# A change to a kernel

A Trainium2 kernel in Tile. Each change is traced through the code before it is run; then its result is given, and at the end why.

## The inputs

From the reference program:

~~~python
D_MODEL = 2048
BATCH = 1
SEQ = 256
DEPTH = 2
BRANCH_WIDTH = D_MODEL // 2
N_BRANCHES = 3
RET_HEADS = 4
RET_WIDTH = BRANCH_WIDTH
RET_HEAD_DIM = RET_WIDTH // RET_HEADS
RET_CHUNK = 128
RET_ROPE_BASE = 10000.0
POOL_WINDOWS = (2, 4, 8, 16)
POOL_GROUPS = len(POOL_WINDOWS)
POOL_WIDTH = BRANCH_WIDTH
POOL_GROUP_DIM = POOL_WIDTH // POOL_GROUPS
ATT_HEAD_DIM = 128
ATT_WIDTH = BRANCH_WIDTH
ATT_Q_HEADS = ATT_WIDTH // ATT_HEAD_DIM
ATT_KV_HEADS = ATT_Q_HEADS // 4
ATT_KV_WIDTH = ATT_KV_HEADS * ATT_HEAD_DIM
ATT_WINDOW = 128
ATT_BLOCK = 128
ROPE_THETA = 500000.0
ROPE_DIMS = ATT_HEAD_DIM // 4
RMS_EPS = 1e-6
NEG_BIG = -1e30
IN_SIZES = (RET_WIDTH, RET_WIDTH, RET_WIDTH, RET_WIDTH,
            POOL_WIDTH, POOL_WIDTH,
            ATT_WIDTH, ATT_KV_WIDTH, ATT_KV_WIDTH, ATT_WIDTH,
            N_BRANCHES * D_MODEL)
IN_WIDTH = sum(IN_SIZES)
kernel_name = "hybrid_retention_pool_swa_encoder"
_drawn_inputs = setup_inputs
def setup_inputs(seed: int = 0) -> dict:
    key = jax.random.key(seed)
    ks = jax.random.split(key, 14)
    f32 = jnp.float32
    D = D_MODEL
    nrm = jax.random.normal
    base = np.log(-np.log1p(-(2.0 ** (-5.0 - np.arange(RET_HEADS))))).astype(np.float32)
    base = jnp.asarray(base)[None, :]
    return {
        "x": nrm(ks[0], (BATCH, SEQ, D), f32),
        "norm_g": 1.0 + 0.02 * nrm(ks[1], (DEPTH, D), f32),
        "w_in": nrm(ks[2], (DEPTH, D, IN_WIDTH), f32) * (D ** -0.5),
        "ret_decay_fwd": base + 0.1 * nrm(ks[3], (DEPTH, RET_HEADS), f32),
        "ret_decay_bwd": base + 0.1 * nrm(ks[4], (DEPTH, RET_HEADS), f32),
        "pool_w": nrm(ks[5], (DEPTH, POOL_GROUPS, POOL_GROUP_DIM, POOL_GROUP_DIM), f32) * (POOL_GROUP_DIM ** -0.5),
        "pool_scale": 1.0 + 0.02 * nrm(ks[6], (DEPTH, POOL_WIDTH), f32),
        "attn_q_gain": 1.0 + 0.02 * nrm(ks[7], (DEPTH, ATT_HEAD_DIM), f32),
        "attn_k_gain": 1.0 + 0.02 * nrm(ks[8], (DEPTH, ATT_HEAD_DIM), f32),
        "attn_sink": 0.5 * nrm(ks[9], (DEPTH, ATT_Q_HEADS), f32),
        "w_ret": nrm(ks[10], (DEPTH, RET_WIDTH, D), f32) * (RET_WIDTH ** -0.5),
        "w_pool": nrm(ks[11], (DEPTH, POOL_WIDTH, D), f32) * (POOL_WIDTH ** -0.5),
        "w_att": nrm(ks[12], (DEPTH, ATT_WIDTH, D), f32) * (ATT_WIDTH ** -0.5),
        "w_out": nrm(ks[13], (DEPTH, D, D), f32) * (D ** -0.5),
    }
def setup_inputs(seed=0):
    import zlib
    import numpy as np
    out = dict(_drawn_inputs(seed))
    spreads = {}
    factors = {'pool_scale': 7.294, 'attn_q_gain': 8.0, 'attn_k_gain': 8.0, 'attn_sink': 8.0}
    for name, (base, spread) in spreads.items():
        noise = np.random.default_rng([zlib.crc32(name.encode()), seed]).standard_normal(out[name].shape)
        drawn = base * np.exp(spread * noise) if base else spread * noise
        out[name] = __import__('jax').numpy.asarray(drawn.astype(out[name].dtype))
    for name, factor in factors.items():
        out[name] = (out[name] * factor).astype(out[name].dtype)
    return out
~~~

## The kernel

This version passes the check below. Parts that the changes do not touch are left out, as marked.

~~~python
import math
from contextlib import ExitStack
import concourse.bass as bass
import concourse.tile as tile
from concourse import mybir
from concourse._compat import with_exitstack
from concourse.masks import make_identity
F32 = mybir.dt.float32
F32R = mybir.dt.float32r
AF = mybir.ActivationFunctionType
ALU = mybir.AluOpType
AX = mybir.AxisListType
PSUM = bass.MemoryType.PSUM
P = 128
S = 256
D = 2048
KD = D // P
DEPTH = 2
W = 1024
KW = W // P
RH = 4
RD = 256
AH = 8
AD = 128
EPS = 1e-6
NEG = -1e30
OFF = {"rq": 0, "rk": 1024, "rv": 2048, "rg": 3072, "pv": 4096, "pg": 5120, "aq": 6144, "akv": 7168, "ag": 7680, "mg": 8704}
POOL_W = (2, 4, 8, 16)
PAD = 8
N_SLOTS = 25
N_RAW, N_HI, N_LO = 4, 4, 3
N_WAKE = 9
def _plan():
    def n_tiles(name, l, c0, nk):
        return [(name, l, k2 * 256, c0, 2, 512) for k2 in range(nk // 2)]
    def t_tiles(l, c0):
        return [("w_in", l, k4 * 512, c0, 4, 256) for k4 in range(KD // 4)]
    plan = []
    for l in range(DEPTH):
        plan += n_tiles("w_in", l, OFF["akv"], KD)
        for j in range(2):
            plan += n_tiles("w_in", l, OFF["aq"] + j * 512, KD)
        for j in range(4):
            plan += t_tiles(l, OFF["ag"] + j * 256)
        for h in range(RH):
            plan += t_tiles(l, OFF["rq"] + h * RD) + t_tiles(l, OFF["rk"] + h * RD)
        for part in ("rv", "rg"):
            for j in range(2):
                plan += n_tiles("w_in", l, OFF[part] + j * 512, KD)
        for g in range(4):
            plan += t_tiles(l, OFF["pv"] + g * 256)
        for g in range(4):
            plan += t_tiles(l, OFF["pg"] + g * 256)
            if g == 2:
                plan.append(("pool_w", l, 0, 0, 4, 256))
        for b, name in ((2, "w_att"), (0, "w_ret"), (1, "w_pool")):
            for c in range(4):
                plan += n_tiles("w_in", l, OFF["mg"] + b * D + c * 512, KD)
                if b == 2 and c == 0:
                    plan.append(("pool_w", l, 512, 0, 4, 256))
                plan += n_tiles(name, l, c * 512, KW)
        for c in range(4):
            plan += n_tiles("w_out", l, c * 512, KD)
    return plan
class Side:
    def __init__(self):
        self.live = []
    def start(self, gen):
        task = Task(gen)
        self.live.append(task)
        return task
    def tick(self):
        for task in list(self.live):
            task.step()
            if task.done:
                self.live.remove(task)
class Task:
    def __init__(self, gen):
        self.gen, self.wait, self.value, self.done = gen, 0, None, False
    def step(self):
        self.wait -= 1
        if self.wait > 0:
            return
        try:
            self.wait = next(self.gen)
        except StopIteration as end:
            self.value, self.done = end.value, True
# ... lines 88 to 90 left out
def kernel_body(
# ... lines 92 to 101 left out
    attn_sink: bass.AP,
    c_rope: bass.AP,
    c_arope: bass.AP,
    c_mask: bass.AP,
# ... lines 106 to 108 left out
):
    nc = tc.nc
    cp = ctx.enter_context(tc.tile_pool(name="cp", bufs=1))
    wp = ctx.enter_context(tc.tile_pool(name="wp", bufs=1))
    sp = ctx.enter_context(tc.tile_pool(name="sp", bufs=1))
    ps_a = ctx.enter_context(tc.tile_pool(name="ps_a", bufs=2, space=PSUM))
    ps_m = ctx.enter_context(tc.tile_pool(name="ps_m", bufs=4, space=PSUM))
    uid = [0]
    def nm(s):
        uid[0] += 1
        return f"{s}_{uid[0]}"
    def slot(shape, dt, s):
        return sp.tile(shape, dt, tag="S", name=nm(s), bufs=N_SLOTS)
    def half(shape, s):
        return sp.tile(shape, F32, tag="S2", name=nm(s), bufs=7)
    def held(shape, s):
        return sp.tile(shape, F32, tag="G", name=nm(s), bufs=8)
    def tiny(shape, s):
        return sp.tile(shape, F32, tag="T", name=nm(s), bufs=24)
    def per_layer(shape, s):
        return cp.tile(shape, F32, tag=s, name=nm(s), bufs=1)
    def acc(s):
        return ps_a.tile([P, 2, 512], F32, tag="acc", name=nm(s))
    def mix(s):
        return ps_m.tile([P, 512], F32, tag="mix", name=nm(s))
    side = Side()
    start, tick = side.start, side.tick
    def need(task):
        if not isinstance(task, Task):
            return task
        if isinstance(task, First) and not task.done:
            task.step()
        while not task.done:
            tick()
        return task.value
    def until(task):
        while not task.done:
            yield 1
        return task.value
    plan = _plan()
    raws, his, los = [], [], []
    used = [0]
    def load_to(n):
        while len(raws) < min(n, len(plan)):
            i = len(raws)
            kk, w = plan[i][4:]
            raw = wp.tile([P, kk, w], F32, tag="raw", name=nm("raw"), bufs=N_RAW)
            if i == 0:
                for k in range(kk):
                    nc.sync.dma_start(out=raw[:, k], in_=weight_tiles[i][:, k * w:(k + 1) * w])
            else:
                nc.sync.dma_start(out=raw.rearrange("p k e -> p (k e)"), in_=weight_tiles[i])
            raws.append(raw)
    def hi_to(n):
        while len(his) < min(n, len(plan)):
            i = len(his)
            hi = wp.tile(list(raws[i].shape), F32R, tag="whi", name=nm("whi"), bufs=N_HI)
            if i == 0:
                for k in range(hi.shape[1]):
                    nc.vector.tensor_copy(hi[:, k], raws[i][:, k])
            else:
                nc.scalar.copy(hi, raws[i])
            his.append(hi)
    def lo_to(n):
        while len(los) < min(n, len(plan)):
            i = len(los)
            lo = wp.tile(list(raws[i].shape), F32R, tag="wlo", name=nm("wlo"), bufs=N_LO)
            if i == 0:
                for k in range(lo.shape[1]):
                    nc.vector.tensor_sub(lo[:, k], raws[i][:, k], his[i][:, k].bitcast(F32))
            else:
                nc.vector.tensor_sub(lo, raws[i], his[i].bitcast(F32))
            los.append(lo)
    def weights():
        i = used[0]
        used[0] += 1
        ahead = min(i, 1) if i < 6 else N_LO - 1
        hi_to(i + ahead + 1)
        lo_to(i + ahead + 1)
        load_to(len(los) + N_RAW)
        hi_to(i + ahead + (1 if ahead < N_LO - 1 else 2))
        return his[i], los[i]
    xa = cp.tile([P, 2, D], F32, name="xa")
    xr = x.rearrange("b (t p) d -> p (b t) d", p=P)
    def load_x(c0, n):
        nc.sync.dma_start(out=xa[:, :, c0:c0 + n], in_=xr[:, :, c0:c0 + n])
    ones = cp.tile([P, P], F32, name="ones")
    nc.vector.memset(ones, 1.0)
    cols = cp.tile([P, 48], F32, name="cols")
    xts = []
    def load_xt(n):
        while len(xts) < n:
            k2 = len(xts)
            xt = slot([P, 2, S], F32, "xt")
            (nc.scalar if 0 < k2 < 4 else nc.sync).dma_start(out=xt, in_=x_t[:, 2 * k2:2 * k2 + 2])
            xts.append(xt)
    nc.scalar.dma_start(out=cols, in_=columns)
    load_xt(1)
# ... lines 207 to 211 left out
    ident = cp.tile([P, P], F32, name="ident")
    make_identity(nc, ident)
    nhalf = cp.tile([P, 16], F32, name="nhalf")
    nc.vector.memset(nhalf, -0.5)
    def g_col(l, k):
        return cols[:, l * KD + k:l * KD + k + 1]
    def ps_col(l, k):
        return cols[:, 32 + l * KW + k:32 + l * KW + k + 1]
    rope = cp.tile([P, 2, S], F32, name="rope")
    arope = cp.tile([P, 2, 2, 32], F32, name="arope")
    mask = cp.tile([P, 2, S], F32, name="mask")
    inv = cp.tile([P, 4, S], F32, name="inv")
    gains = cp.tile([P, 2, DEPTH, AD], F32, name="gains")
    sink = cp.tile([P, DEPTH * AH], F32, name="sink")
    nsink = cp.tile([P, DEPTH * AH], F32, name="nsink")
    dec = cp.tile([P, 2, DEPTH * RH], F32, name="dec")
    lgd = cp.tile([P, 2, DEPTH * RH], F32, name="lgd")
    def rest_task():
        yield 3
        for c in range(4):
            load_x(c * 512, 512)
            yield 1
        nc.sync.dma_start(out=gains[:, 0], in_=attn_q_gain.partition_broadcast(P))
        nc.sync.dma_start(out=gains[:, 1], in_=attn_k_gain.partition_broadcast(P))
        yield 1
        nc.sync.dma_start(out=rope, in_=c_rope)
        yield 1
        nc.sync.dma_start(out=arope, in_=c_arope)
        nc.sync.dma_start(out=mask, in_=c_mask)
        nc.sync.dma_start(out=sink, in_=attn_sink.rearrange("l h -> (l h)").partition_broadcast(P))
        yield 2
        nc.sync.dma_start(out=dec[:, 0], in_=ret_decay_fwd.rearrange("l h -> (l h)").partition_broadcast(P))
        nc.sync.dma_start(out=dec[:, 1], in_=ret_decay_bwd.rearrange("l h -> (l h)").partition_broadcast(P))
        nc.sync.dma_start(out=inv, in_=c_inv.partition_broadcast(P))
        yield 8
        nc.vector.tensor_scalar(nsink, sink, -1.0, None, ALU.mult)
    def split(dst_hi, dst_lo, src, scale=None):
        if scale is None:
            nc.scalar.copy(dst_hi, src)
            nc.vector.tensor_sub(dst_lo, src, dst_hi.bitcast(F32))
        else:
            nc.scalar.activation(dst_hi, src, AF.Copy, scale=scale)
            nc.vector.scalar_tensor_tensor(dst_lo, src, scale, dst_hi.bitcast(F32), ALU.mult, ALU.subtract)
    def gemm_n(act, nk, early=False):
        pt = [mix("pn0"), mix("pn1")] if early else acc("pn")
        n2 = nk // 2
        kept = []
        def products(k2, a2, hi, lo, t):
            ts = slice(t * P, (t + 1) * P)
            order = [(kk, ai, w) for kk in range(2) for ai, w in ((0, hi), (0, lo), (1, hi))]
            if k2 == 0:
                order.sort(key=lambda o: o[2] is lo)
            for n, (kk, ai, w) in enumerate(order):
                nc.tensor.matmul(pt[t] if early else pt[:, t, :], lhsT=a2[:, kk, ai, ts], rhs=w[:, kk], start=k2 == 0 and n == 0, stop=k2 == n2 - 1 and n == 5)
        def first_products(a2, hi, lo):
            for ai, w in ((0, hi), (1, hi), (0, lo)):
                for kk in range(2):
                    for t in range(2):
                        nc.tensor.matmul(pt[:, t, :], lhsT=a2[:, kk, ai, t * P:(t + 1) * P], rhs=w[:, kk], start=ai == 0 and w is hi and kk == 0, stop=False)
        for k2 in range(n2):
            if used[0] == 0:
                hi_to(1)
                a2 = need(act[0])
                hi, lo = weights()
                need(act[1])
                first_products(a2, hi, lo)
                tick()
                continue
            a2 = need(act[k2])
            hi, lo = weights()
            if k2 + 1 < n2 and isinstance(act[k2 + 1], First):
                need(act[k2 + 1])
            products(k2, a2, hi, lo, 0)
            if early and k2 >= n2 - 2:
                kept.append((k2, a2, hi, lo, 1))
            else:
                products(k2, a2, hi, lo, 1)
            if k2 + 1 < n2:
                tick()
        for args in kept:
            products(*args)
        return pt
    def gemm_t(act):
        pt = acc("pt")
        for k4 in range(KD // 4):
            hi, lo = weights()
            for kk in range(4):
                k = k4 * 4 + kk
                a = need(act[k // 2])[:, k % 2]
                for e in range(2):
                    es = slice(e * P, (e + 1) * P)
                    def big(start, stop):
                        nc.tensor.matmul(pt[:, e, :], lhsT=hi[:, kk, es], rhs=a.rearrange("p h n -> p (h n)"), start=start, stop=stop)
                    def small():
                        nc.tensor.matmul(pt[:, e, 0:S], lhsT=lo[:, kk, es], rhs=a[:, 0, :], start=False, stop=False)
                    if k == 0:
                        big(True, False)
# ... lines 309 to 315 left out
    def summed(pt):
        b = half([P, 2, S], "tb")
        nc.scalar.copy(b, pt[:, :, S:2 * S])
        yield 1
        s = half([P, 2, S], "ts")
        nc.vector.tensor_add(s, pt[:, :, 0:S], b)
        return s, b
    def transposed(blocks, s):
        pt = mix(s)
        for i, b in enumerate(blocks):
            nc.tensor.transpose(pt[:, i * P:(i + 1) * P], b, ident)
        return pt
    def mm3(ps, a, b, first, last):
        nc.tensor.matmul(ps, lhsT=a[0], rhs=b[0], start=first, stop=False)
        nc.tensor.matmul(ps, lhsT=a[0], rhs=b[1], start=False, stop=False)
        nc.tensor.matmul(ps, lhsT=a[1], rhs=b[0], start=False, stop=last)
    def split_t(pt, s):
        o = slot([P, 2, 2, S], F32R, s)
        split(o[:, :, 0, :], o[:, :, 1, :], pt.rearrange("p (i n) -> p i n", i=2))
        return o
    def rsqrt(dst, src, n):
        nc.gpsimd.tensor_tensor(out=dst, in0=src, in1=nhalf[:, 0:n], op=ALU.pow)
    def ht_turn(k2):
        return transposed([xa[:, t, (k2 * 2 + i) * P:(k2 * 2 + i + 1) * P] for i in range(2) for t in range(2)], "pht")
    def ht_split(l, k2, pt):
        ht = slot([P, 2, 2, S], F32R, "ht")
        for i in range(2):
            nc.scalar.activation(ht[:, i, 0, :], pt[:, i * S:(i + 1) * S], AF.Copy, scale=g_col(l, k2 * 2 + i))
        for i in range(2):
            nc.vector.scalar_tensor_tensor(ht[:, i, 1, :], pt[:, i * S:(i + 1) * S], g_col(l, k2 * 2 + i), ht[:, i, 0, :].bitcast(F32), ALU.mult, ALU.subtract)
        return ht
    def stats(ss, c, ts=(0, 1)):
        for t in ts:
            junk = half([P, 512], "junk")
            nc.scalar.activation(junk, xa[:, t, c * 512:(c + 1) * 512], AF.Square, accum_out=ss[:, t, c:c + 1])
    def first_ht(k2):
        return ht_split(0, k2, xts[k2].rearrange("p k n -> p (k n)"))
        yield
    def scales_task(ss):
        yield 1
        st = tiny([P, 2], "st")
        nc.vector.reduce_sum(st, ss, axis=AX.X)
        ms = tiny([P, 2], "ms")
        nc.vector.tensor_scalar(ms, st, 1.0 / D, EPS, ALU.mult, ALU.add)
        rstd = per_layer([P, 2], "rstd")
        rsqrt(rstd, ms, 2)
        yield 1
        rs2 = per_layer([P, 2], "rs2")
        nc.vector.tensor_tensor(rs2, rstd, rstd, ALU.mult)
        nc.vector.tensor_scalar(rs2, rs2, 1.0 / AD, None, ALU.mult)
        dgs = []
        for t in range(2):
            dg = half([P, P], "dg")
            nc.vector.tensor_scalar(dg, ident, rstd[:, t:t + 1], None, ALU.mult)
            dgs.append(dg)
        tok.update(rstd=rstd, rs2=rs2)
        yield 1
        prb = mix("prb")
        for t in range(2):
            nc.tensor.matmul(prb[:, t * P:(t + 1) * P], lhsT=ones, rhs=dgs[t], start=True, stop=True)
        yield 1
        rbc = per_layer([P, S], "rbc")
        nc.vector.tensor_copy(rbc, prb[:, 0:S])
        rrope = per_layer([P, 2, S], "rrope")
        nc.vector.tensor_tensor(rrope, rope, rbc[:, None, :].to_broadcast([P, 2, S]), ALU.mult)
        tok.update(rbc=rbc, rrope=rrope)
    tok = {}
    def first_scales(ss):
        yield 5
        for c in range(4):
            stats(ss, c)
            if c < 3:
                yield 1
        return (yield from scales_task(ss))
    def wake():
        junk = tiny([P, 2], "junk0")
        nc.scalar.activation(junk, ones[:, 0:2], AF.Copy, scale=ones[:, 0:1])
        pw = mix("pw")
        for i in range(N_WAKE):
            nc.tensor.matmul(pw[:, 0:P], lhsT=ones, rhs=ones, start=True, stop=True)
    ht = [First(first_ht(k2)) for k2 in range(KD // 2)]
# ... lines 397 to 399 left out
    for l in range(DEPTH):
        def sc(t):
            return tok["rstd"][:, t:t + 1]
        def gate_task(pt):
            s, sg = yield from summed(pt)
            nc.vector.tensor_tensor(s, s, tok["rbc"][:, None, :].to_broadcast([P, 2, S]), ALU.mult)
            nc.scalar.activation(sg, s, AF.Sigmoid)
            yield 1
            o = held([P, 2, S], "silu")
            nc.vector.tensor_tensor(o, s, sg, ALU.mult)
            return o
        def qk_task(pt, nh, which):
            sq = slot([P, 2, nh, AD], F32, "sq")
            src = pt[:, :, 0:nh * AD]
# ... lines 414 to 445 left out
        def kv_task(pt):
            while "rs2" not in tok:
                yield 1
            av = slot([P, 2, 2, 2 * AD], F32R, "av")
            for t in range(2):
                split(av[:, t, 0, :], av[:, t, 1, :], pt[:, t, 2 * AD:4 * AD], sc(t))
            return av
# ... lines 453 to 459 left out
        aq = []
# ... lines 461 to 489 left out
        scale = AD ** -0.5
        def attend_task(h, ut):
            yield 1 + 5 * h
            yield from until(agt[3])
# ... lines 494 to 533 left out
        def rot_task(pt):
            s, b = yield from summed(pt)
            ta = half([P, 2, S], "ta")
            nc.vector.tensor_tensor(ta, s, tok["rrope"][:, 0:1, :].to_broadcast([P, 2, S]), ALU.mult)
            nc.vector.tensor_tensor(b, s, tok["rrope"][:, 1:2, :].to_broadcast([P, 2, S]), ALU.mult)
            yield 1
            nc.vector.tensor_tensor(ta[:, 0], ta[:, 0], b[:, 1], ALU.subtract)
            nc.vector.tensor_tensor(ta[:, 1], ta[:, 1], b[:, 0], ALU.add)
            o = slot([P, 2, 2, S], F32R, "rot")
            split(o[:, :, 0, :], o[:, :, 1, :], ta)
            return o
# ... lines 545 to 560 left out
        ut_att = []
        attention = [start(attend_task(h, ut_att)) for h in range(AH)]
        scts = []
        for h in range(RH):
# ... lines 565 to 568 left out
            scts.append(start(scores_task(h, qt, kt)))
        def rv_task(pt, outs):
            yield 1
            for t in range(2):
                v = slot([P, 2, 512], F32R, "rv")
                split(v[:, 0], v[:, 1], pt[:, t], sc(t))
                outs.append(v)
# ... lines 576 to 579 left out
        for task in attention:
            need(task)
        def rg_task(pt):
            sgs = []
            for t in range(2):
                sg = half([P, 512], "sgr")
                nc.scalar.activation(sg, pt[:, t], AF.Sigmoid, scale=sc(t))
                sgs.append(sg)
            yield 1
            g = slot([P, 2, 512], F32, "rg")
            for t in range(2):
                nc.vector.scalar_tensor_tensor(g[:, t], pt[:, t], sc(t), sgs[t], ALU.mult, ALU.mult)
            return g
        def retain_task(h, rg_t):
            yield 1 + 2 * (h % 2)
            yield from until(rv_t)
            sct = yield from until(scts[h])
            rg = yield from until(rg_t)
            pro = mix("pro")
            hs = slice((h % 2) * RD, (h % 2 + 1) * RD)
            for nt in range(2):
                ns = slice(nt * P, (nt + 1) * P)
                for mt in range(2):
                    v = rv[(h // 2) * 2 + mt]
                    mm3(pro[:, nt * S:(nt + 1) * S], (sct[:, mt, 0, ns], sct[:, mt, 1, ns]), (v[:, 0, hs], v[:, 1, hs]), mt == 0, mt == 1)
            yield 1
            s2 = tiny([P, 2], "s2")
            for nt in range(2):
                junk = half([P, S], "junk2")
                nc.scalar.activation(junk, pro[:, nt * S:(nt + 1) * S], AF.Square, accum_out=s2[:, nt:nt + 1])
            yield 1
            m2 = tiny([P, 2], "m2")
            nc.vector.tensor_scalar(m2, s2, 1.0 / RD, EPS * RD, ALU.mult, ALU.add)
            rr = tiny([P, 2], "rr")
            rsqrt(rr, m2, 2)
            yield 1
            u = half([P, 2, S], "ur")
            for nt in range(2):
                nc.vector.scalar_tensor_tensor(u[:, nt], pro[:, nt * S:(nt + 1) * S], rr[:, nt:nt + 1], rg[:, nt, hs], ALU.mult, ALU.mult)
            yield 1
            pu = transposed([u[:, nt, i * P:(i + 1) * P] for i in range(2) for nt in range(2)], "pu")
            yield 1
            return split_t(pu, "utr")
        ut_ret = []
        for j in range(2):
            rg_t = start(rg_task(gemm_n(ht, KD)))
            tick()
            ut_ret += [start(retain_task(2 * j + i, rg_t)) for i in range(2)]
        def pooled_task(g, pt):
            s, _ = yield from summed(pt)
            yield 1
            L = S + 2 * PAD
            u = slot([P, 2, L], F32, "up")
            nc.vector.memset(u[:, :, 0:PAD], 0.0)
            nc.vector.memset(u[:, :, PAD + S:L], 0.0)
            nc.vector.tensor_tensor(u[:, :, PAD:PAD + S], s, tok["rbc"][:, None, :].to_broadcast([P, 2, S]), ALU.mult)
            cur = u
            a, b = 0, L
            d = 0
            for i in range(g + 1):
                nx = slot([P, 2, L], F32, "win")
                if i == 0:
                    a += 1
                    nc.vector.tensor_tensor(nx[:, :, a:b], cur[:, :, a:b], cur[:, :, a - 1:b - 1], ALU.add)
                    d = 1
                else:
                    a += d
                    b -= d
                    nc.vector.tensor_tensor(nx[:, :, a:b], cur[:, :, a - d:b - d], cur[:, :, a + d:b + d], ALU.add)
                    d *= 2
                cur = nx
                if i % 2 == 0:
                    yield 1
            m = half([P, 2, S], "pm")
            nc.vector.tensor_tensor(m, cur[:, :, PAD:PAD + S], inv[:, g:g + 1, :].to_broadcast([P, 2, S]), ALU.mult)
            nc.vector.tensor_tensor(m, m, u[:, :, PAD:PAD + S], ALU.subtract)
            o = slot([P, 2, 2, S], F32R, "pt")
            nc.scalar.copy(o[:, :, 0, :], m)
            yield 1
            nc.vector.tensor_sub(o[:, :, 1, :], m, o[:, :, 0, :].bitcast(F32))
            return o
        def pool_out_task(g, py):
            yield 1
            y = half([P, 2, S], "y")
            for e in range(2):
                nc.vector.scalar_tensor_tensor(y[:, e], py[:, e * S:(e + 1) * S], ps_col(l, 2 * g + e), pgt[g].value[:, e], ALU.mult, ALU.mult)
            ut = slot([P, 2, 2, S], F32R, "utp")
            nc.scalar.copy(ut[:, :, 0, :], y)
            yield 1
            nc.vector.tensor_sub(ut[:, :, 1, :], y, ut[:, :, 0, :].bitcast(F32))
            return ut
        def pool_out(g2):
            hi, lo = weights()
            tasks = []
            for gi in range(2):
                g = 2 * g2 + gi
                p = need(pools[g])
                py = mix("py")
                for e in range(2):
                    es = slice(e * P, (e + 1) * P)
                    for dt in range(2):
                        r = gi * 2 + dt
                        mm3(py[:, e * S:(e + 1) * S], (hi[:, r, es], lo[:, r, es]), (p[:, dt, 0, :], p[:, dt, 1, :]), dt == 0, dt == 1)
                need(pgt[g])
                tasks.append(start(pool_out_task(g, py)))
            tick()
            return tasks
        pools, pgt, ut_pool = [], [], []
        for g in range(4):
            pools.append(start(pooled_task(g, gemm_t(ht))))
            tick()
        for g in range(4):
            pgt.append(start(gate_task(gemm_t(ht))))
            tick()
            if g == 2:
                ut_pool += pool_out(0)
        def merge_task(b, c, pt, gs):
            yield 1
            if b == 0:
                m = slot([P, 2, 512], F32, "mrg")
                merged.append(m)
                for t in range(2):
                    nc.vector.tensor_tensor(m[:, t], pt[:, t], gs[t], ALU.mult)
                return
            m = merged[c]
            for t in range(2):
                nc.vector.tensor_tensor(gs[t], pt[:, t], gs[t], ALU.mult)
                nc.vector.tensor_tensor(m[:, t], m[:, t], gs[t], ALU.add)
        def turn_task(c, j, merge_t):
            yield from until(merge_t)
            m = merged[c]
            yield 1 + j
            pm = transposed([m[:, t, (2 * j + i) * P:(2 * j + i + 1) * P] for i in range(2) for t in range(2)], "pmt")
            yield 1
            return split_t(pm, "mt")
        merged = []
        mt_tiles = []
        for b, ut in enumerate((ut_att, ut_ret, ut_pool)):
            for c in range(4):
                pt = gemm_n(ht, KD)
                gs = []
                for t in range(2):
                    g = half([P, 512], "mg")
                    nc.scalar.activation(g, pt[:, t], AF.Sigmoid, scale=sc(t))
                    gs.append(g)
                tick()
                if b == 0 and c == 0:
                    ut_pool += pool_out(1)
                merge_t = start(merge_task(b, c, gemm_n(ut, KW), gs))
                tick()
                if b == 2:
                    mt_tiles += [start(turn_task(c, j, merge_t)) for j in range(2)]
        last = l + 1 == DEPTH
        if not last:
            ss = per_layer([P, 2, 4], "ss")
        orr = out.rearrange("b (t p) d -> p (b t) d", p=P)
        def residual_task(c, pt):
            cs = slice(c * 512, (c + 1) * 512)
            yield 1
            for t in range(2):
                nc.vector.tensor_tensor(xa[:, t, cs], pt[:, t], xa[:, t, cs], ALU.add)
            stats(ss, c)
            return
        def next_ht(nl, k2, residual_t):
            yield from until(residual_t)
            yield 1 + k2 % 2
            pt = ht_turn(k2)
            yield 1
            return ht_split(nl, k2, pt)
        def next_scales(residual_t):
            yield from until(residual_t)
            tok.clear()
            return (yield from scales_task(ss))
        ht_next = []
        for c in range(4):
# ... lines 755 to 761 left out
            else:
                o = slot([P, 2, 512], F32, "o")
                cs = slice(c * 512, (c + 1) * 512)
                if c < 3:
                    for t in range(2):
                        nc.vector.tensor_tensor(o[:, t], pt[:, t], xa[:, t, cs], ALU.add)
                        nc.sync.dma_start(out=orr[:, t, cs], in_=o[:, t])
                    tick()
                    continue
                nc.vector.tensor_tensor(o[:, 0], pt[0], xa[:, 0, cs], ALU.add)
                nc.sync.dma_start(out=orr[:, 0, cs], in_=o[:, 0])
                for i, queue in enumerate((nc.scalar, nc.sync)):
                    js = slice(c * 512 + i * 256, c * 512 + (i + 1) * 256)
                    nc.vector.tensor_tensor(o[:, 1, i * 256:(i + 1) * 256], pt[1][:, i * 256:(i + 1) * 256], xa[:, 1, js], ALU.add)
                    queue.dma_start(out=orr[:, 1, js], in_=o[:, 1, i * 256:(i + 1) * 256])
                tick()
        ht = ht_next
def _laid_out(inputs):
    import numpy as np
    a = {name: np.asarray(v) for name, v in inputs.items()}
    x = a["x"]
    plan = _plan()
    tiles = np.empty((len(plan), P, 1024), np.float32)
    for i, (name, l, r0, c0, kk, w) in enumerate(plan):
        mat = a[name][l]
        if name == "pool_w":
            mat = mat.reshape(W, 256)
        tiles[i] = mat[r0:r0 + kk * P, c0:c0 + w].reshape(kk, P, w).transpose(1, 0, 2).reshape(P, kk * w)
    rows = np.concatenate([a["norm_g"].reshape(DEPTH * KD, P), a["pool_scale"].reshape(DEPTH * KW, P)])
    return {"x": x, "x_t": x[0].T.reshape(KD, P, S).transpose(1, 0, 2), "columns": rows.T, "weight_tiles": tiles,
            **{name: a[name] for name in ("ret_decay_fwd", "ret_decay_bwd", "attn_q_gain", "attn_k_gain", "attn_sink")}}
_OUTS = [((1, S, D), "float32")]
def _constants():
    import numpy as np
    f = np.float32
    n = np.arange(S, dtype=f)
    inv = (f(1.0) / (f(10000.0) ** np.linspace(0.0, 1.0, RD // 2, dtype=f))).astype(f)
    ang = (inv[:, None] * n[None, :]).astype(f).astype(np.float64)
    rope = np.stack([np.cos(ang), np.sin(ang)], axis=1).astype(f)
    ainv = (f(500000.0) ** (-np.arange(16, dtype=f) / f(16))).astype(f)
    aang = (n[:, None] * ainv[None, :]).astype(f).astype(np.float64)
    ar = np.stack([np.concatenate([t, t], axis=1) for t in (np.cos(aang), np.sin(aang))]).astype(f)
    arope = ar.reshape(2, 2, P, 32).transpose(2, 0, 1, 3)
    i = np.arange(S)
    diff = i[None, :] - i[:, None]
# ... lines 807 to 813 left out
def kernel(**inputs):
# ... lines 815 to 823 left out
    for name, a in given.items():
        a = _np.ascontiguousarray(a)
        arrays[f"in_{name}_dram"] = a
        args.append(nc.dram_tensor(f"in_{name}_dram", a.shape, _mybir.dt.from_np(a.dtype), kind="ExternalInput").ap())
    for i, (shape, dtype) in enumerate(_OUTS):
        dt = _mybir.dt.from_np(_np.dtype(dtype))
        args.append(nc.dram_tensor(f"out_{i}_dram", shape, dt, kind="ExternalOutput").ap())
# ... lines 831 to 836 left out
~~~

## The check

Each version is built for the chip and then run in the instruction-level simulator with its race detector on. The run must end, and the outputs must be finite and agree with the reference within bounds. A version can fail by a data race, a semaphore race, a deadlock, NaN or inf, wrong values, a read of memory that it has not written, or a refusal by the build. The simulator fills memory that was never written with NaN and refuses most reads of bytes that still belong to an earlier tile. Tile gives a tile its slot at its first write; tiles of one tag take their slots in the order in which the code first writes them, while other ready work may be reordered; a deadlock over slots is found when the kernel is built. The race detector takes semaphore waits and drains, with what follows from them, as order. Queue order serves between TensorE's matmuls and transposes, except in the row-tile case below; on another engine it does not order a compute instruction's write after an earlier compute instruction's read, whatever the distance. It also counts as data races, when nothing orders them, two engines on one PSUM bank and 32-partition quadrant, reads included; two matmuls from different row tiles of one tiling mode into one bank and quadrant; and two Pool instructions in which different Q7 cores both read or both write the same 16 partitions, the cores being counted from each operand's start partition. A wait on an engine's compute instruction covers its earlier compute instructions. Most reads of SBUF or PSUM bytes last written under another tensor's name are refused, padding included.

## Change 1, to the kernel above

~~~diff
--- before.py
+++ after.py
@@ -30,38 +30,71 @@
 N_SLOTS = 25
 N_RAW, N_HI, N_LO = 4, 4, 3
 N_WAKE = 9
+COMBOS_AT = 8
+MERGE_STD = (("mg", 2), ("mg", 3), ("mg", 0), ("w", 0), ("mg", 1), ("w", 1))
+BRANCHES = ((2, "w_att"), (0, "w_ret"), (1, "w_pool"))
+AFTER = {12: "P1", 14: "P2", 17: "Q5", 23: "P6", 26: "Q3", 29: "P7", 34: "Q4"}
 def _plan():
+    tiles, uses = [], []
+    def tile_no(name, l, rows, c0, w):
+        tiles.append((name, l, rows, c0, w))
+        return len(tiles) - 1
     def n_tiles(name, l, c0, nk):
-        return [(name, l, k2 * 256, c0, 2, 512) for k2 in range(nk // 2)]
+        return [(name, l, [k2 * 256, k2 * 256 + P], c0, 512) for k2 in range(nk // 2)]
     def t_tiles(l, c0):
-        return [("w_in", l, k4 * 512, c0, 4, 256) for k4 in range(KD // 4)]
-    plan = []
+        return [("w_in", l, [(k4 * 4 + i) * P for i in range(4)], c0, 256) for k4 in range(KD // 4)]
+    def use(ts):
+        uses.extend(("tile", tile_no(*t)) for t in ts)
+    def pool_tiles(l, g2):
+        use([("pool_w", l, [g2 * 512 + i * P for i in range(4)], 0, 256)])
+    def merge(l, b, name, late_pool):
+        quarter = {}
+        for i in range(2):
+            for j in range(2):
+                for q in range(2):
+                    quarter[i, j, q] = tile_no(name, l, [(4 * q + 2 * kk + i) * P for kk in range(2)], 1024 + 512 * j, 512)
+        n = 0
+        for what, c in MERGE_STD:
+            ts = n_tiles("w_in", l, OFF["mg"] + b * D + c * 512, KD) if what == "mg" else n_tiles(name, l, c * 512, KW)
+            for t in ts:
+                use([t])
+                n += 1
+                for q in range(2) if n in AFTER else ():
+                    stage = {"P1": 0, "Q5": 1, "P6": 2, "Q4": 3}
+                    prod = AFTER[n]
+                    if prod in stage:
+                        st = stage[prod]
+                        uses.append(("chain", (l, b, q), st, quarter[((0, 0), (0, 1), (1, 1), (1, 0))[st] + (q,)],
+                                     None if st == 3 else quarter[((0, 1), (1, 1), (1, 0))[st] + (q,)]))
+                    elif prod == "P7":
+                        uses.append(("sum", quarter[0, 1, q], quarter[1, 1, q]))
+                    else:
+                        uses.append(("tile", quarter[1, 0 if prod == "P2" else 1, q]))
+            if what == "mg" and c == 2 and late_pool:
+                pool_tiles(l, 1)
     for l in range(DEPTH):
-        plan += n_tiles("w_in", l, OFF["akv"], KD)
+        use(n_tiles("w_in", l, OFF["akv"], KD))
         for j in range(2):
-            plan += n_tiles("w_in", l, OFF["aq"] + j * 512, KD)
+            use(n_tiles("w_in", l, OFF["aq"] + j * 512, KD))
         for j in range(4):
-            plan += t_tiles(l, OFF["ag"] + j * 256)
+            use(t_tiles(l, OFF["ag"] + j * 256))
         for h in range(RH):
-            plan += t_tiles(l, OFF["rq"] + h * RD) + t_tiles(l, OFF["rk"] + h * RD)
+            use(t_tiles(l, OFF["rq"] + h * RD) + t_tiles(l, OFF["rk"] + h * RD))
         for part in ("rv", "rg"):
             for j in range(2):
-                plan += n_tiles("w_in", l, OFF[part] + j * 512, KD)
+                use(n_tiles("w_in", l, OFF[part] + j * 512, KD))
+        merge(l, *BRANCHES[0], False)
         for g in range(4):
-            plan += t_tiles(l, OFF["pv"] + g * 256)
+            use(t_tiles(l, OFF["pv"] + g * 256))
         for g in range(4):
-            plan += t_tiles(l, OFF["pg"] + g * 256)
+            use(t_tiles(l, OFF["pg"] + g * 256))
             if g == 2:
-                plan.append(("pool_w", l, 0, 0, 4, 256))
-        for b, name in ((2, "w_att"), (0, "w_ret"), (1, "w_pool")):
-            for c in range(4):
-                plan += n_tiles("w_in", l, OFF["mg"] + b * D + c * 512, KD)
-                if b == 2 and c == 0:
-                    plan.append(("pool_w", l, 512, 0, 4, 256))
-                plan += n_tiles(name, l, c * 512, KW)
+                pool_tiles(l, 0)
+        merge(l, *BRANCHES[1], True)
+        merge(l, *BRANCHES[2], False)
         for c in range(4):
-            plan += n_tiles("w_out", l, c * 512, KD)
-    return plan
+            use(n_tiles("w_out", l, c * 512, KD))
+    return tiles, uses
 class Side:
     def __init__(self):
         self.live = []
@@ -112,7 +145,7 @@
     wp = ctx.enter_context(tc.tile_pool(name="wp", bufs=1))
     sp = ctx.enter_context(tc.tile_pool(name="sp", bufs=1))
     ps_a = ctx.enter_context(tc.tile_pool(name="ps_a", bufs=2, space=PSUM))
-    ps_m = ctx.enter_context(tc.tile_pool(name="ps_m", bufs=4, space=PSUM))
+    ps_m = ctx.enter_context(tc.tile_pool(name="ps_m", bufs=1, space=PSUM))
     uid = [0]
     def nm(s):
         uid[0] += 1
@@ -129,8 +162,12 @@
         return cp.tile(shape, F32, tag=s, name=nm(s), bufs=1)
     def acc(s):
         return ps_a.tile([P, 2, 512], F32, tag="acc", name=nm(s))
+    ring = ["m0", "m1", "m2", "m3"]
+    def bank(tag, s):
+        return ps_m.tile([P, 512], F32, tag=tag, name=nm(s))
     def mix(s):
-        return ps_m.tile([P, 512], F32, tag="mix", name=nm(s))
+        ring.append(ring.pop(0))
+        return bank(ring[-1], s)
     side = Side()
     start, tick = side.start, side.tick
     def need(task):
@@ -145,22 +182,37 @@
         while not task.done:
             yield 1
         return task.value
-    plan = _plan()
+    tiles, uses = _plan()
     raws, his, los = [], [], []
     used = [0]
+    chains = {}
+    def tile_of(n):
+        _, _, rows, _, w = tiles[n]
+        return [P, len(rows), w], weight_tiles[n].rearrange("p (k e) -> p k e", k=len(rows))
     def load_to(n):
-        while len(raws) < min(n, len(plan)):
+        while len(raws) < min(n, len(uses)):
             i = len(raws)
-            kk, w = plan[i][4:]
-            raw = wp.tile([P, kk, w], F32, tag="raw", name=nm("raw"), bufs=N_RAW)
+            kind = uses[i][0]
+            if kind == "chain":
+                _, key, stage, no, _ = uses[i]
+                if stage == 0:
+                    shape, src = tile_of(no)
+                    chains[key] = slot(shape, F32, "chain")
+                    nc.sync.dma_start(out=chains[key], in_=src)
+                raws.append(chains[key])
+                continue
+            shape, src = tile_of(uses[i][1])
+            raw = wp.tile(shape, F32, tag="raw", name=nm("raw"), bufs=N_RAW)
             if i == 0:
-                for k in range(kk):
-                    nc.sync.dma_start(out=raw[:, k], in_=weight_tiles[i][:, k * w:(k + 1) * w])
+                for k in range(shape[1]):
+                    nc.sync.dma_start(out=raw[:, k], in_=src[:, k])
             else:
-                nc.sync.dma_start(out=raw.rearrange("p k e -> p (k e)"), in_=weight_tiles[i])
+                nc.sync.dma_start(out=raw, in_=src)
+            if kind == "sum":
+                nc.gpsimd.dma_start(out=raw, in_=tile_of(uses[i][2])[1], accum_op=ALU.add)
             raws.append(raw)
     def hi_to(n):
-        while len(his) < min(n, len(plan)):
+        while len(his) < min(n, len(uses)):
             i = len(his)
             hi = wp.tile(list(raws[i].shape), F32R, tag="whi", name=nm("whi"), bufs=N_HI)
             if i == 0:
@@ -170,7 +222,7 @@
                 nc.scalar.copy(hi, raws[i])
             his.append(hi)
     def lo_to(n):
-        while len(los) < min(n, len(plan)):
+        while len(los) < min(n, len(uses)):
             i = len(los)
             lo = wp.tile(list(raws[i].shape), F32R, tag="wlo", name=nm("wlo"), bufs=N_LO)
             if i == 0:
@@ -178,6 +230,8 @@
                     nc.vector.tensor_sub(lo[:, k], raws[i][:, k], his[i][:, k].bitcast(F32))
             else:
                 nc.vector.tensor_sub(lo, raws[i], his[i].bitcast(F32))
+            if uses[i][0] == "chain" and uses[i][4] is not None:
+                nc.gpsimd.dma_start(out=raws[i], in_=tile_of(uses[i][4])[1], accum_op=ALU.add)
             los.append(lo)
     def weights():
         i = used[0]
@@ -252,7 +306,7 @@
         else:
             nc.scalar.activation(dst_hi, src, AF.Copy, scale=scale)
             nc.vector.scalar_tensor_tensor(dst_lo, src, scale, dst_hi.bitcast(F32), ALU.mult, ALU.subtract)
-    def gemm_n(act, nk, early=False):
+    def gemm_n(act, nk, early=False, between=None):
         pt = [mix("pn0"), mix("pn1")] if early else acc("pn")
         n2 = nk // 2
         kept = []
@@ -286,6 +340,8 @@
                 kept.append((k2, a2, hi, lo, 1))
             else:
                 products(k2, a2, hi, lo, 1)
+            if between:
+                between()
             if k2 + 1 < n2:
                 tick()
         for args in kept:
@@ -625,6 +681,132 @@
             rg_t = start(rg_task(gemm_n(ht, KD)))
             tick()
             ut_ret += [start(retain_task(2 * j + i, rg_t)) for i in range(2)]
+        def add_merged(first, m, part, gate):
+            if first:
+                nc.vector.tensor_tensor(m, part, gate, ALU.mult)
+            else:
+                nc.vector.tensor_tensor(gate, part, gate, ALU.mult)
+                nc.vector.tensor_tensor(m, m, gate, ALU.add)
+        def merge_task(first, c, pt, gs):
+            yield 1
+            for t in range(2):
+                add_merged(first, merged[c][:, t], pt[:, t], gs[t])
+        def corner_task(first, c, t, gates, op, a, b):
+            yield 1
+            while c not in gates:
+                yield 1
+            g = gates[c][t]
+            if op is not None:
+                part = half([P, 512], "part")
+                nc.vector.tensor_tensor(part, a, b, op)
+            else:
+                part = a
+            add_merged(first, merged[c][:, t], part, g)
+        def combos_task(j, ut, outs):
+            yield 1 + 2 * j
+            u = ut[j]
+            u = (yield from until(u)) if isinstance(u, Task) else u
+            s = half([P, 2, S], "us")
+            nc.vector.tensor_tensor(s, u[:, :, 0, :].bitcast(F32), u[:, :, 1, :].bitcast(F32), ALU.add)
+            c = half([P, 4, P], "uc")
+            a11, a21, a12, a22 = s[:, 0, 0:P], s[:, 0, P:S], s[:, 1, 0:P], s[:, 1, P:S]
+            nc.vector.tensor_tensor(c[:, 0], a21, a22, ALU.subtract)
+            nc.vector.tensor_tensor(c[:, 1], c[:, 0], a11, ALU.subtract)
+            nc.vector.tensor_tensor(c[:, 2], a11, a21, ALU.subtract)
+            nc.vector.tensor_tensor(c[:, 3], a12, c[:, 1], ALU.add)
+            o = slot([P, 4, 2, P], F32R, "uo")
+            split(o[:, :, 0, :], o[:, :, 1, :], c)
+            return o
+        def turn_task(c, j, done):
+            for task in done:
+                yield from until(task)
+            m = merged[c]
+            yield 1 + j
+            pm = transposed([m[:, t, (2 * j + i) * P:(2 * j + i + 1) * P] for i in range(2) for t in range(2)], "pmt")
+            yield 1
+            return split_t(pm, "mt")
+        def merge_branch(which, ut, late_pool=None):
+            first, last = which == 0, which == 2
+            gates, combos, snaps, done = {}, [], {}, {}
+            state = {"n": 0}
+            ring[:] = ["m2", "m3"]
+            def snap(name, src):
+                snaps[name] = held([P, 512], name)
+                nc.scalar.copy(snaps[name], src)
+            def corner(c, t, op, a, b):
+                if c not in merged:
+                    merged[c] = slot([P, 2, 512], F32, "mrg")
+                done[c, t] = start(corner_task(first, c, t, gates, op, a, b))
+            def product(name):
+                if name == "P1":
+                    state["x"] = bank("m0", "px")
+                if name in ("P2", "Q5"):
+                    state["v"] = bank("m1", "pv")
+                acc_ = state["x"] if name in ("P1", "P6", "P7", "Q4") else state["v"]
+                fresh = name in ("P1", "P2", "Q5")
+                for q in range(2):
+                    hi, lo = weights()
+                    for kk in range(2):
+                        j = 2 * q + kk
+                        if name in ("P1", "P2", "Q4"):
+                            i, t = {"P1": (0, 0), "P2": (1, 0), "Q4": (1, 1)}[name]
+                            u = need(ut[j])
+                            a = [u[:, i, h, t * P:(t + 1) * P] for h in range(2)]
+                        else:
+                            u = need(combos[j])
+                            a = [u[:, ("Q5", "P6", "P7", "Q3").index(name), h] for h in range(2)]
+                        for n, (ah, w) in enumerate(((a[0], hi), (a[0], lo), (a[1], hi))):
+                            nc.tensor.matmul(acc_, lhsT=ah, rhs=w[:, kk], start=fresh and q == 0 and kk == 0 and n == 0,
+                                             stop=q == 1 and kk == 1 and n == 2, skip_group_check=not fresh)
+                if name == "P1":
+                    snap("p1", acc_)
+                elif name == "P2":
+                    corner(2, 0, ALU.add, acc_, snaps["p1"])
+                elif name == "Q5":
+                    snap("q5", acc_)
+                elif name == "P6":
+                    snap("u2", acc_)
+                elif name == "Q3":
+                    corner(3, 0, ALU.subtract, acc_, snaps["u2"])
+                elif name == "P7":
+                    snap("u3", acc_)
+                    corner(3, 1, ALU.subtract, snaps["q5"], snaps["u3"])
+                else:
+                    corner(2, 1, None, acc_, None)
+            def between():
+                state["n"] += 1
+                if state["n"] == COMBOS_AT:
+                    combos.extend(start(combos_task(j, ut, combos)) for j in range(4))
+                if state["n"] in AFTER:
+                    product(AFTER[state["n"]])
+            for what, c in MERGE_STD:
+                if what == "mg":
+                    pt = gemm_n(ht, KD, between=between)
+                    gates[c] = []
+                    for t in range(2):
+                        g = held([P, 512], "mg") if c >= 2 else half([P, 512], "mg")
+                        nc.scalar.activation(g, pt[:, t], AF.Sigmoid, scale=sc(t))
+                        gates[c].append(g)
+                    tick()
+                    if c == 2 and late_pool:
+                        late_pool()
+                else:
+                    if c not in merged:
+                        merged[c] = slot([P, 2, 512], F32, "mrg")
+                    pt = gemm_n(ut, KW, between=between)
+                    done[c, 0] = done[c, 1] = start(merge_task(first, c, pt, gates[c]))
+                    tick()
+                    if last:
+                        for j in range(2):
+                            mt_of[c, j] = start(turn_task(c, j, [done[c, 0]]))
+            if last:
+                for c in (2, 3):
+                    for j in range(2):
+                        mt_of[c, j] = start(turn_task(c, j, [done[c, 0], done[c, 1]]))
+            ring[:] = ["m0", "m1", "m2", "m3"] if not last else ring
+            return
+        merged, mt_of = {}, {}
+        merge_branch(0, ut_att)
         def pooled_task(g, pt):
             s, _ = yield from summed(pt)
             yield 1
@@ -693,42 +875,12 @@
             tick()
             if g == 2:
                 ut_pool += pool_out(0)
-        def merge_task(b, c, pt, gs):
-            yield 1
-            if b == 0:
-                m = slot([P, 2, 512], F32, "mrg")
-                merged.append(m)
-                for t in range(2):
-                    nc.vector.tensor_tensor(m[:, t], pt[:, t], gs[t], ALU.mult)
-                return
-            m = merged[c]
-            for t in range(2):
-                nc.vector.tensor_tensor(gs[t], pt[:, t], gs[t], ALU.mult)
-                nc.vector.tensor_tensor(m[:, t], m[:, t], gs[t], ALU.add)
-        def turn_task(c, j, merge_t):
-            yield from until(merge_t)
-            m = merged[c]
-            yield 1 + j
-            pm = transposed([m[:, t, (2 * j + i) * P:(2 * j + i + 1) * P] for i in range(2) for t in range(2)], "pmt")
-            yield 1
-            return split_t(pm, "mt")
-        merged = []
-        mt_tiles = []
-        for b, ut in enumerate((ut_att, ut_ret, ut_pool)):
-            for c in range(4):
-                pt = gemm_n(ht, KD)
-                gs = []
-                for t in range(2):
-                    g = half([P, 512], "mg")
-                    nc.scalar.activation(g, pt[:, t], AF.Sigmoid, scale=sc(t))
-                    gs.append(g)
-                tick()
-                if b == 0 and c == 0:
-                    ut_pool += pool_out(1)
-                merge_t = start(merge_task(b, c, gemm_n(ut, KW), gs))
-                tick()
-                if b == 2:
-                    mt_tiles += [start(turn_task(c, j, merge_t)) for j in range(2)]
+        def late_pool():
+            ut_pool.extend(pool_out(1))
+        merge_branch(1, ut_ret, late_pool)
+        merge_branch(2, ut_pool)
+        ring[:] = ["m0", "m1", "m2", "m3"]
+        mt_tiles = [mt_of[c, j] for c in range(4) for j in range(2)]
         last = l + 1 == DEPTH
         if not last:
             ss = per_layer([P, 2, 4], "ss")
@@ -780,13 +932,14 @@
     import numpy as np
     a = {name: np.asarray(v) for name, v in inputs.items()}
     x = a["x"]
-    plan = _plan()
+    plan, _ = _plan()
     tiles = np.empty((len(plan), P, 1024), np.float32)
-    for i, (name, l, r0, c0, kk, w) in enumerate(plan):
+    for i, (name, l, rows, c0, w) in enumerate(plan):
         mat = a[name][l]
         if name == "pool_w":
             mat = mat.reshape(W, 256)
-        tiles[i] = mat[r0:r0 + kk * P, c0:c0 + w].reshape(kk, P, w).transpose(1, 0, 2).reshape(P, kk * w)
+        for k, r0 in enumerate(rows):
+            tiles[i][:, k * w:(k + 1) * w] = mat[r0:r0 + P, c0:c0 + w]
     rows = np.concatenate([a["norm_g"].reshape(DEPTH * KD, P), a["pool_scale"].reshape(DEPTH * KW, P)])
     return {"x": x, "x_t": x[0].T.reshape(KD, P, S).transpose(1, 0, 2), "columns": rows.T, "weight_tiles": tiles,
             **{name: a[name] for name in ("ret_decay_fwd", "ret_decay_bwd", "attn_q_gain", "attn_k_gain", "attn_sink")}}
~~~

### Trace

1. The hunks in order.
 - Constants and `_plan`: now returns `tiles, uses`. Use kinds are "tile", "chain" and "sum". Branch 0 (attention) moves ahead of the pool projections.
 - `ps_m`: `bufs=1`, with tags m0..m3 chosen by `ring`/`bank`.
 - `load_to`/`lo_to`: chain tiles in tag "S", accumulating DMAs from gpsimd.
 - `gemm_n`: a `between` callback.
 - New merge code: `corner_task`, `combos_task`, `merge_branch`, using tags "S" (`mrg`, `uo`), "S2", "G", and PSUM m0/m1.
 - Old merge removed, and `late_pool` called inside branch 1.
 - `_laid_out`: row lists.

2. Plan order against consumption. Per branch the standard uses are mg2 (8), mg3 (16), mg0 (24), w0 (28), mg1 (36), w1 (40). The `AFTER` keys 12, 14, 17, 23, 26, 29, 34 each add two uses. The kernel counts `state["n"]` after each k2's products and calls `product`, which takes two `weights()`. Pool tiles follow mg2 in branch 1, and `late_pool()` runs after `gates[2]`. The order matches.

3. Is the seven-product algebra right? With c0 = a21-a22, c1 = c0-a11, c2 = a11-a21, c3 = a12+c1:
 - P1 + P6 gives u2 = a11b11 + c1(b11+b12+b22).
 - Q5 + Q3 - u2 = a11b12 + a12b22, which is corner (3,0).
 - u3 = u2 + c2(b12+b22), and q5 - u3 = a21b12 + a22b22, which is corner (3,1).
 - u3 + a22(b11+b12+b22+b21) = a21b11 + a22b21, which is corner (2,1).
 - P2 + p1 is corner (2,0).

 Rows `(4*q + 2*kk + i)*P` match `j = 2*q + kk`, half i. Values hold.

4. Does a chain's accumulation land before the next stage's hi? The accumulate is issued in `lo_to` just after that stage's lo. Stage 1 comes several uses after stage 0, while hi runs only one use ahead of lo. So each hi and lo is written in code between the proper accumulates, and Tile derives the waits from those accesses. An accumulating DMA from GpSimd is the form that the Trainium skill's DMA page requires (software descriptors), and its warning about a second access to the same bytes is met by those waits.

5. PSUM. `ps_a` takes 2 x 2 banks and m0..m3 take four, so eight banks in all. During a branch `ring` is m2, m3 while m0 and m1 hold `px`/`pv`. x is started by P1 and reused by P6, P7 and Q4 with `start=False`; each bank has one group at a time, so no second start clears the bits of a sum under way. P2's and Q5's `pv` are separate tiles on m1, the second waiting for P2's corner read. That corner waits for `gates[2]`, filled at n=8, before P2 at n=14. Closed.

6. Tag "G", 8 buffers. Branch 1 holds four gates for columns 2 and 3, then p1, q5, u2, u3: eight at most, with silu 2 and 3 draining after `late_pool`. The tile size stays 2 KiB. No overflow is evident here.

7. Tag "S" has `N_SLOTS = 25`, unchanged. Is branch 0 within it? Live there: `ht` 8 (KD//2), `ut_att` 4 (the w gemm reads KW//2 = 4), `ut_ret` 4, `uo` 4, chains 2, making 22. `mrg` for c=2 arrives at n=14 and for c=3 at n=26, making 24. `mrg` 0 is first written in `merge_task` after w0: its first tick only yields, and the second tick comes after the n=29 callback, where P7 makes the last read of `uo`. So `uo` is past its last use in code by then. Branch 0 has a legal order.

8. Branch 1, the same count, between n=17 and n=29.
 - `ht`: 8, still read by mg0, mg1 and all of branch 2.
 - `mrg`: 4, all first written in branch 0 (`merged` is created once per layer, and `add_merged` updates it in place).
 - `ut_ret`: 4, read by w0, by Q4 at n=34 (`need(ut[j])`, half 1), and by w1.
 - `utp`: 4. Two come from `pool_out(0)`, and two from `late_pool` just after n=8. All are read only in branch 2.
 - `uo`: 4, from `combos_task` started at n=8 (`o = slot([P, 4, 2, P], F32R, "uo")`). Each holds all four combinations, so it is alive from Q5 (n=17) to P7 (n=29).
 - chains: 2, one per q (`chains[key] = slot(shape, F32, "chain")`), alive from before P1 (n=12) to Q4 (n=34).

 The sum is 8 + 4 + 4 + 4 + 4 + 2 = 26, one more than 25.

9. Can any of the 26 be released in time?
 - The old pool inputs `pt` 2 and 3 are already excluded, as are `ut_att` and `rv`.
 - `ut_ret` cannot go before w1.
 - `utp` 2 and 3 are started before Q5 in code. `pool_out_task` yields once before its write, so they are written within the first ticks after n=8.
 - The latest `uo` task, j=3, starts with `yield 1 + 2*j`, that is 7, then writes its slot. `need(combos[j])` in Q5 forces it by n=17 in any case.

 Whichever of these tiles is written last in tag order must wait for one of the other 25 to be released.

10. Could reordering open a gap? Suppose the waiting tile is `uo` for j=3. Q5's second q reads it. Chains are freed only after Q4's hi and lo, and the other `uo` only after P7. Suppose instead it is a chain or a `utp`. P1's hi needs the chain and precedes Q5's hi in `whi` order, so P7 cannot be reached without it. A `utp` precedes the last `uo` in tag order, so that `uo` cannot be given a slot before it. Every candidate closes a cycle. The slot is reserved by first-write order within the tag, so other ready work does not help.

11. Checking the one count that might shrink: is `utp` in tag "S"? Yes: `ut = slot([P, 2, 2, S], F32R, "utp")`. Is `mrg`? `slot([P, 2, 512], F32, "mrg")`, yes. Before the change the comparable peak was `ht` 8 + att 4 + ret 4 + pool 4 + `mrg` 4 = 24, which agrees with 25 being enough then. The change moves attention out (-4) and adds `uo` and chains (+6).

12. Remaining places. `_laid_out` copies the same rows k by k. `last` inside `merge_branch` is local and does not touch the layer's `last`. Branch 2 needs 8 + 4 + 4 + 4 + 2 = 22 plus two `mt` tiles, so 24. These are sound. The lines left out do not bear on the branch 1 count, as every listed tile is allocated or read in printed code.

13. Weighing. Values, PSUM and DMA order hold. The tag "S" demand of 26 against 25 in branch 1 of layer 0 is met on every schedule, since all 26 tiles have reads still ahead that depend on the missing one. The forecast is a cyclic wait over slots, reported when the kernel is built.

Verdict before the run: it deadlocks (chance of passing: 10 in 100).

### Result

The version deadlocked.

~~~text
DeadlockException: Deadlock detected!
Tile uo_1040_5386 (needed by I-5387, InstTensorCopy from kernel.py::304) is waiting for a slot of tag 'S' of pool 'sp' (bufs=25); all of that tag's slots are held by chain_984_5126, chain_989_5148, ht_18_135, ht_21_145, ht_28_174, ht_32_197, ht_36_220, ht_40_244, ht_44_268, ht_54_304, mrg_678_3496, mrg_731_3752, mrg_745_3816, mrg_792_4057, uo_1009_5242, uo_1026_5319, uo_995_5185, utp_1001_5210, utp_1003_5215, utp_946_4914, utp_948_4919, utr_582_3053, utr_594_3105, utr_628_3271, utr_640_3323.
Tile whi_1096_5659 (needed by I-5660, InstTensorCopy from kernel.py::222) is waiting for a slot of tag 'whi' of pool 'wp' (bufs=4); all of that tag's slots are held by whi_1047_5416, whi_1074_5554, whi_1087_5617, whi_1093_5640.
Tile wlo_1094_5654 (needed by I-5655, InstTensorTensor from kernel.py::232) is waiting for a slot of tag 'wlo' of pool 'wp' (bufs=3); all of that tag's slots are held by wlo_1051_5435, wlo_1075_5568, wlo_1091_5636.
Tile raw_1095_5656 (needed by I-5657, InstDMACopy from kernel.py::210) is waiting for a slot of tag 'raw' of pool 'wp' (bufs=4); all of that tag's slots are held by raw_1079_5589, raw_1082_5601, raw_1086_5615, raw_1092_5638.
If the tiles on a line above must be live at the same time, raise bufs= for their tag or give some of them another tag.
  line 984, in kernel: with _tile.TileContext(nc) as tc:
~~~

## Trying a fix

Step 8 found this. The 25 holders of tag 'S' are eight ht, four mrg, four utr, four utp, three uo and chain_984 and chain_989; uo_1040 is the 26th. The chains are weight staging, so moving them to tag "raw" leaves 24 without another SBUF buffer.

~~~diff
--- before.py
+++ after.py
@@ -198,5 +198,5 @@
                 if stage == 0:
                     shape, src = tile_of(no)
-                    chains[key] = slot(shape, F32, "chain")
+                    chains[key] = wp.tile(shape, F32, tag="raw", name=nm("chain"), bufs=N_RAW)
                     nc.sync.dma_start(out=chains[key], in_=src)
                 raws.append(chains[key])
~~~

Tag "S" drops to 24 of 25 in branch 1, and the space total stays, as a chain is a 4 KiB tile like raw. Two of the four raw slots are now held from P1 to Q4; the other two turn over in use order, so no cycle appears. Chain stages never take a new slot. The risk is a second fault that the deadlock hid, in the accumulating DMAs or in another tag. Chance of passing: 76 in 100.

The patched version passed the check.

The run confirms that the build finds an order and that the outputs agree with the reference; the patched version was not run on a chip. The patch cures the fault and keeps the whole change. It gives up prefetch room: each branch's two chains hold two of the four "raw" slots until Q4's split. "Chain stages never take a new slot" is false for stage 0, which takes one; the later stages do not.

## Why change 1 failed

The rule, from the message and from Tile's slot order, is that a tile of tag "S" waits at its first write until one of `N_SLOTS` tiles is released.

Before the change the second branch (`ut_ret`) held 20 long-lived tiles of that tag, well under the limit. The change adds four `uo` and two chains to them and leaves the limit alone. Those 20, the other three `uo` and the two chains all have reads that come after the missing tile's first read and wait for it, which is what closes the cycle.

On a chip. The build stops while the instructions are being ordered, so no program exists and nothing reaches a chip.

The trace in hindsight. The forecast was right. Steps 8 to 10 decided it: the count of 26 is exact.

Step 8's "alive from Q5 (n=17)" is late: `yield 1 + 2 * j` makes the j=3 task write in the tick after n=14, so the 26th tile is asked for before Q5.

Step 11's "= 24" is false: the old fourth `mrg` was written after the last read of `ut_att`, so 23 had to coexist.

Step 12's "so 24" is false: `mt` is first written after P7 has read `uo`, so the third branch needs 22.

The first result settles branch 1's slots. The patched version settles, in simulation, the doubts on accumulating DMAs, PSUM banks and tag "G". It also shows that 25 slots of "S" are enough once the chains are elsewhere.

To carry over. When a change adds long-lived tiles to a shared tag, count at each first write the new tile and every tile already written whose last read must come later, including results made early for a later branch, and compare the largest sum with the tag's `bufs`.
